# A change to a kernel

A Trainium2 kernel in raw Bass. Each change is traced through the code before it is run; then its result is given, and at the end why.

## The inputs

From the reference program:

~~~python
D_MODEL = 1024
BATCH = 1
SEQ = 128
DEPTH = 2
DEC_BATCH = 1
DEC_SEQ = 256
PAST_LEN = 128
GRID_W = 64
N_MOD = 6
EPS = 1e-6
POOL_WIDTH = 256
POOL_GROUPS = 4
POOL_GROUP_CH = POOL_WIDTH // POOL_GROUPS
POOL_WINDOWS = (2, 4, 8, 16)
SSD_WIDTH = 256
SSD_HEAD_DIM = 64
SSD_HEADS = SSD_WIDTH // SSD_HEAD_DIM
SSD_GROUPS = 2
SSD_STATE = 128
SSD_CONV = 5
SSD_CHUNK = 128
SSD_CONV_CH = SSD_WIDTH + 2 * SSD_GROUPS * SSD_STATE
ATT_HEADS = 4
ATT_HEAD_DIM = 64
ATT_QK = 2 * ATT_HEAD_DIM
ATT_V = 2 * ATT_HEAD_DIM
ATT_WIDTH = ATT_HEADS * ATT_V
Q_BLOCK = 128
ROPE_THETA = 10000.0
MIX_WIDTH = POOL_WIDTH + SSD_WIDTH + ATT_WIDTH
IN_COLS = POOL_WIDTH + SSD_WIDTH + SSD_CONV_CH + 2 * SSD_HEADS + 2 * ATT_HEADS * ATT_QK + ATT_HEADS * ATT_V
PEER_HEADS = 8
PEER_KEYS = 128
PEER_EXPERTS = PEER_KEYS * PEER_KEYS
PEER_TOPK = 16
PEER_QDIM = 256
PEER_HALF = PEER_QDIM // 2
PEER_BLOCK = 128
kernel_name = "hybrid_pool_ssd_diffattn_peer_dit_step"
~~~

The reference program's inputs, by name, type and shape:

~~~text
x_prompt: float32 [1, 128, 1024]
x_sample: float32 [1, 256, 1024]
cache_attn_k: float32 [1, 2, 128, 4, 128]
cache_attn_v: float32 [1, 2, 128, 4, 128]
state_ssd_fwd: float32 [1, 2, 4, 64, 128]
state_ssd_bwd: float32 [1, 2, 4, 64, 128]
c: float32 [1, 1024]
c_ctx: float32 [1024]
mod_w: float32 [2, 1024, 6144]
mod_b: float32 [2, 6144]
norm1_w: float32 [2, 1024]
norm2_w: float32 [2, 1024]
w_in: float32 [2, 1024, 2824]
pool_w: float32 [2, 4, 64, 64]
pool_scale: float32 [2, 256]
ssd_conv_w: float32 [2, 768, 5]
ssd_conv_b: float32 [2, 768]
ssd_A_log: float32 [2, 2, 4]
ssd_dt_bias: float32 [2, 2, 4]
ssd_D: float32 [2, 2, 4]
ssd_norm_w: float32 [2, 256]
attn_lambda: float32 [2, 4, 64]
attn_subln_w: float32 [2, 128]
w_out: float32 [2, 1024, 1024]
peer_wq: float32 [2, 1024, 2048]
peer_keys: float32 [2, 2, 8, 128, 128]
peer_u: float32 [2, 16384, 1024]
peer_v: float32 [2, 16384, 1024]
final_norm_w: float32 [1024]
~~~

## The kernel

This version passes the check below. Parts that the changes do not touch are left out, as marked.

~~~python
from contextlib import ExitStack
import numpy as np
import concourse.bass as bass
from concourse import mybir
ALU = mybir.AluOpType
ACT = mybir.ActivationFunctionType
F32 = mybir.dt.float32
U32 = mybir.dt.uint32
I32 = mybir.dt.int32
AX_X = mybir.AxisListType.X
P = 128
D = 1024
DB = D // P
DEPTH = 2
EPS = 1e-6
POOL_WINDOWS = (2, 4, 8, 16)
GRID_W = 64
# ... lines 18 to 22 left out
PEER_HEADS = 8
TOPK = 16
EXPERTS = 128 * 128
PICKS = PEER_HEADS * TOPK
CHUNK = 512
BANKS = 4
RING = 10
UNIT = 4
OTHER_TAPS = (0, 1, 3, 4)
LOT = 64
SHARE = 16
QUAD = 32
LENT_FROM, LENT_UNTIL = 16, 96
SCORED_FROM, BEGUN_UNTIL = 80, 16
TURNED_FROM, TURNED_UNTIL = 28, 40
LAG = 19
# ... lines 39 to 46 stand in the diff
RANK = 1024.0
LOWEST = -3.0e38
STEPS = 2 * DEPTH
# ... lines 50 to 53 left out
W_SLOTS = 2
W_PLACES = 5
BEHIND_PLACES = range(2 * DB * CHUNK // D, RING)
MOD_ROWS = 62
MOD_SUMS = {"first": [(0, j) for j in (2, 3, 0, 1)], "second": [(0, j) for j in (4, 5, 8, 9, 6, 7)],
            "next": [(1, j) for j in (2, 3, 0, 1, 4, 5, 8, 9, 6, 7, 10, 11)], "last": [(0, 10), (0, 11)]}
MOD_SUM_OF = {which: name for name, members in MOD_SUMS.items() for which in members}
# ... lines 61 to 64 left out
MOD_BESIDE = {"cum": [(1, 10)], "summed": [(1, 11), (0, 10)], "states": [(0, 11)]}
def mod_at(*points):
    return [which for point in points for which in MOD_AT[point]]
MOD_EARLY = mod_at("cum", "summed", "states", "scanned", ("head", 0), ("head", 1), ("head", 2))
MOD_LATE = mod_at("keys", "turned")
MOD_LAST = [which for point in ("cum", "summed", "states") for which in MOD_BESIDE[point]]
# ... lines 71 to 76 stand in the diff
def shape_constants():
    j, i = np.arange(P)[:, None], np.arange(P)[None, :]
# ... lines 79 to 89 left out
    row = (n // GRID_W).astype(np.float32)[:, None] * inv.astype(np.float32)
    col = (n % GRID_W).astype(np.float32)[:, None] * inv.astype(np.float32)
# ... lines 92 to 97 left out
    at, where = 0, {}
# ... lines 99 to 108 left out
    lat = np.concatenate(bands[:4], 1).astype(np.float32)
# ... lines 110 to 118 left out
    def after(self, name, *key):
        if not self.known:
            return self.sems[name], 1
        return self.sems[name], self.known[name, *key]
# ... lines 123 to 127 left out
def build_pass(nc, io, where, known):
    jobs, events = known or ({}, {})
    stack = ExitStack()
    with stack:
        def sb(name, cols, dt=F32, rows=P):
            return stack.enter_context(nc.sbuf_tensor(name, [rows, cols], dt))
        sems = {n: stack.enter_context(nc.semaphore(n)) for n in EVENTS}
        for n in range(BANKS):
# ... lines 136 to 142 stand in the diff
        mark, after = M.mark, M.after
        numbers = {}
        took = []
        x = [sb(f"x{t}", D) for t in range(3)]
        hn = [sb(f"hn{t}", D) for t in range(3)]
        mod_a, mod_b, mod_g1 = sb("mod_a", D), sb("mod_b", D), sb("mod_g1", D)
        mod_g2 = sb("mod_g2", D)
# ... lines 150 to 159 stand in the diff
        par = sb("par", 520)
# ... lines 161 to 167 stand in the diff
        acc = [stack.enter_context(nc.psum_tensor(f"acc{n}", [P, CHUNK], F32)) for n in range(2)]
        h_kept = stack.enter_context(nc.psum_tensor("h_kept", [P, D], F32))
# ... lines 170 to 173 left out
        quad = c("quads", 0, QUAD)
        tri = [c("tri", 0, P), c("tri", P, P)]
        mask = [c("mask", 0, P), c("mask", P, P)]
        def region(at, n):
            return work[:, at:at + n]
# ... lines 179 to 271 left out
        cond = sb("cond", DB * MOD_ROWS)
# ... lines 273 to 281 left out
        def dots_at(k, t):
# ... lines 283 to 292 stand in the diff
            n = len(numbers)
            numbers[key] = n
            if n >= BANKS:
                pe.wait_ge(sems["psum_taken", n % BANKS], n // BANKS)
            return psum[n % BANKS]
# ... lines 298 to 301 left out
        def made(*key):
            n = numbers.get(key, number(key))
            return sems["psum_full", n % BANKS], 1
# ... lines 305 to 311 left out
        class Step:
            def __init__(self, k):
                self.k, self.layer, self.s = k, k // 2, 1 - k % 2
                self.first = k % 2 == 0
                self.lat = self.s == 0
                self.T = 2 - self.s
                self.X = 2 * self.s
                self.N = P * self.T
# ... lines 320 to 325 stand in the diff
        chunks = []
        for st in steps:
# ... lines 328 to 362 left out
        def chunk_line(*key):
            return w_places[w_place[chunk_no[key]]][:, 0:DB * W_IN.get(key[0], (0, CHUNK))[1]]
        def chunk(*key):
            return chunk_line(*key).rearrange("p (b n) -> p b n", b=DB)
        def chunk_landed(*key):
            n = chunk_no[key]
            return w_landed[w_place[n]], 16 * w_filled[n]
        plans = gather_plans(steps)
        stream, after_step = [], {}
        for k, plan in enumerate(plans):
            for name, events in plan.items():
                if name is None:
                    after_step[k] = len(stream)
                for kind, ek, t, i in events:
                    if kind == "f":
                        stream.append((kind, ek, t, i))
                    elif kind in "uv":
                        stream += [(kind, ek, t, r) for r in range(i * UNIT, (i + 1) * UNIT)]
        first_v = next(key for key in stream if key[0] == "v")
        row_no = {key: n for n, key in enumerate(stream)}
        slots = [held[:, :] for held in rows]
        wide = {n: ring[:, n * D:(n + 2) * D] for n in range(0, RING, 2)}
        extra = []
        def spare(views, first, last):
            extra.append((range(len(slots), len(slots) + len(views)), first, last))
            slots.extend(views)
        def spare_line(line, n, first, last):
# ... lines 390 to 402 stand in the diff
        extra.append((range(in_left + 2, in_left + 8), scored[1], after_step[1]))
        extra.append((range(in_left + 2, in_left + 7), row_no["u", 2, 0, 0], begun))
        extra.append((range(in_all + 4, in_all + 8), scored[3], after_step[3]))
        lent_by_step = {2: after_step[1], 3: begun}
        lent = len(slots)
        lent_from, turned_from, lent_until, turned_until = {}, {}, {}, {}
        for k in (1, 3):
            beside_rows = ("u", k - 1, 0), ("v", k - 1, 0)
            lent_from[k], lent_until[k] = row_no[*beside_rows[0], LENT_FROM], row_no[*beside_rows[1], LENT_UNTIL]
            turned_from[k], turned_until[k] = row_no[*beside_rows[0], TURNED_FROM], row_no[*beside_rows[1], TURNED_UNTIL]
        spare([hn[2][:, :], mod_g2[:, :]], lent_from[1], lent_until[1])
# ... lines 414 to 420 stand in the diff
        for n in range(len(stream)):
            free = list(range(RING)) + [i for which, first, last in extra if first <= n < last for i in which]
            if stream[n][0] == "f":
# ... lines 424 to 428 left out
            slot_of.append(slot)
            held_before[n] = sorted({last_in[i] for i in taken_now if i in last_in})
            for i in taken_now:
# ... lines 432 to 438 stand in the diff
            dotted_before[key] = dotted
# ... lines 440 to 444 left out
        def sums_of(k, t):
            return used_after["f" if steps[k].lat else "v", k, t, PICKS - 1]
# ... lines 447 to 567 left out
        def _(pool):
            for n, (kind, k, t, r) in enumerate(stream):
                col = (steps[k].X + t) * PICKS
# ... lines 571 to 574 left out
                if kind == "v" and r == 0:
                    pool.wait_ge(*after("picked", k, t))
# ... lines 577 to 586 left out
                if n == lent_from[1]:
# ... lines 588 to 593 stand in the diff
                    pool.wait_ge(*after("h_kept", 2, 0))
                if n == turned_from[3]:
                    pool.wait_ge(*full("hT1", 3, 1, 1))
                for before in (stream[m] for m in held_before[n]):
                    pool.wait_ge(u_used if before[0] == "u" else v_used, used_after[before])
                at = idx if kind == "u" else vidx
                nc.gpsimd.indirect_dma_start(
                    row(kind, k, t, r)[0], None, io["peer_both" if kind == "f" else "peer_one"],
                    bass.IndirectOffsetOnAxis(ap=at[:, col + r:col + r + 1], axis=0))\
                    .then_inc(row_landed[slot_of[n]], 16)
        @block.tensor
        def _(pe):
            mm, tr = nc.tensor.matmul, nc.tensor.transpose
            def modulation(members):
                for layer, j in members:
                    whole = MOD_SUMS[MOD_SUM_OF[layer, j]]
                    pe.wait_ge(*chunk_landed("mod", layer, j))
# ... lines 611 to 637 left out
            def turn_rows(st):
                lane = slice(QUAD * st.layer, QUAD * st.layer + 8)
# ... lines 640 to 644 left out
            def widen_beside(st, i):
                if i == 1:
                    pe.wait_ge(*after("mod_whole", "next" if st.layer else "second"))
                if i in WIDEN_BEHIND:
                    vec, name, half = WIDEN_BEHIND[i]
# ... lines 650 to 655 left out
            def turn_h(st, which, only=None):
                name = ("hT1", "hT2")[which]
                for t in range(st.T) if only is None else (only,):
                    pe.wait_ge(*after(("h1", "h2")[which], st.k, t))
                    for half in range(2):
# ... lines 661 to 664 left out
                        ins.then_inc(*made(name, st.k, t, half))
            def project(st, name, n, slot=0, key=None, only=None):
                k = st.k
                key = key or (name, k)
                pe.wait_ge(*chunk_landed(*key))
                w = chunk(*key)
                for t in range(st.T) if only is None else (only,):
                    jk = (name, k, t)
                    p = job(pe, *jk)
                    for b in range(DB):
# ... lines 675 to 684 stand in the diff
                                 start=(b == 0), stop=(b == DB - 1))
                    ins.then_inc(*made("xb", st.k, bb))
            def tile_ahead(st):
# ... lines 688 to 694 stand in the diff
                yield "start"
# ... lines 696 to 698 left out
                if k:
                    turn_h(st, 0, behind)
# ... lines 701 to 722 stand in the diff
                p = job(pe, "cum", k)
# ... lines 724 to 729 left out
                ins.then_inc(*made("cum", k))
                for t in range(T):
                    if st.lat:
                        pe.wait_ge(*after("rope", k, t))
                    else:
                        pe.wait_ge(*taken("k", k, t))
                    for side in range(2):
# ... lines 737 to 740 left out
                        ins.then_inc(*made("qkT", k, t, side))
# ... lines 742 to 782 left out
                        add_groups(("next", "last")[t])
# ... lines 784 to 891 left out
                def key_scores(t, i):
# ... lines 893 to 898 left out
                    ins.then_inc(*made("ps", k, t, i))
                for b in range(16):
                    p = job(pe, "pq", k, b)
                    if b % 4 == 0:
                        pe.wait_ge(*chunk_landed("wq", k, b // 4))
# ... lines 904 to 906 left out
                    ins.then_inc(*made("pq", k, b))
                    if b in st.scores_at:
                        i = st.scores_at[b]
# ... lines 910 to 915 stand in the diff
                pe.wait_ge(*taken("pq", k, 15))
# ... lines 917 to 925 left out
            def spread_h(k, t, g):
                pe.wait_ge(u_used, dotted_before["f", k, t, g * QUAD])
# ... lines 928 to 935 left out
            def gather(kind, k, t, i):
# ... lines 937 to 941 left out
                if kind == "p":
                    if i == 0:
                        pe.wait_ge(*after("acc_free", *previous_tile(steps, k, t)))
                    pe.wait_ge(*after("vw", k, t, i))
                    for j in range(DUO):
                        r = i * DUO + j
# ... lines 948 to 954 stand in the diff
                if kind != "v":
                    return
                if i == 0 and ("v", k, t, 0) != first_v:
                    pe.wait_ge(*after("acc_free", *previous_tile(steps, k, t)))
                r = i * UNIT
                if r % SHARE == 0:
                    pe.wait_ge(*after("vw", k, t, r // SHARE))
                w = vw_of(k, t, r // SHARE)
                for pair in (0, 2):
# ... lines 964 to 966 left out
                    for half in range(2):
                        for j in (pair, pair + 1):
                            at = (r + j) % SHARE * QUAD
                            lane = QUAD * ((j + 2 * half) % 4)
                            ins = mm(acc[half][lane:lane + QUAD, :], w[:, at:at + QUAD],
                                     two[j - pair][0][:, half * CHUNK:(half + 1) * CHUNK], start=(r == 0), stop=(r + 4 == PICKS))
                            if half:
                                ins.then_inc(v_used, 1)
            run_beside(steps, plans, modulation_first, opening, tile_ahead, dense, gather)
        @block.scalar
        def _(act):
# ... lines 978 to 989 left out
            def widen_beside(st, i):
# ... lines 991 to 994 left out
                if i in WIDEN_BEHIND:
                    vec, name, half = WIDEN_BEHIND[i]
# ... lines 997 to 1007 left out
            def square(st, which, only=None):
                for t in range(st.T) if only is None else (only,):
# ... lines 1010 to 1018 left out
                    col = t + norm_at(st, which)
                    A(hn[st.X + t][:, :], x[st.X + t][:, :], ACT.Square, accum_out=ss[:, col:col + 1])\
                        .then_inc(*mark("ss", st.k, which, t))
            def turn_h(st, which, only=None):
# ... lines 1023 to 1025 left out
                for t in range(st.T) if only is None else (only,):
                    for half in range(2):
                        if which == 0:
                            act.wait_ge(*full(name, st.k, t, half))
# ... lines 1030 to 1032 left out
                            ins.then_inc(*take(name, st.k, t, half))
# ... lines 1034 to 1036 left out
            def tile_ahead(st):
                square(st, 0, 0)
                turn_h(st, 0, 0)
# ... lines 1040 to 1045 stand in the diff
                    square(st, 0, 1 if st.ahead else None)
                yield "start"
                if st.first:
                    carry(columns_of[:, :], bank("columns", st.layer)[:, 0:32], "columns", st.layer)
                yield "h"
                turn_h(st, 0, 1 if st.ahead else None)
# ... lines 1052 to 1062 stand in the diff
                yield "rope"
                for t in range(T):
                    carry(dtraw[:, 8 * t:8 * t + 8], bank("dt", k, t)[:, 0:8], "dt", k, t)
                act.wait_ge(*after("par_in", st.layer))
                if k in lent_by_step:
                    act.wait_ge(u_used, used_by("u", lent_by_step[k]))
                    act.wait_ge(v_used, used_by("v", lent_by_step[k]))
                for b in (4, 5):
                    middle_tap(st, b)
# ... lines 1072 to 1077 stand in the diff
                if st.first:
                    act.wait_ge(*after("par_in", st.layer))
# ... lines 1080 to 1082 left out
                act.wait_ge(*after("dt_abs", k))
                A(dt_u[:, 0:8 * T], dt_u[:, 0:8 * T], ACT.Exp, scale=-1.0).then_inc(*mark("dt_exp", k))
# ... lines 1085 to 1090 stand in the diff
                act.wait_ge(*after("nacs", k))
                A(cumsum[:, 0:24 * T], cumsum[:, 0:24 * T], ACT.Exp).then_inc(*mark("decays", k))
# ... lines 1093 to 1104 left out
                A(st.L.conv[:, :, 0:N], st.L.conv[:, :, 0:N], ACT.Silu).then_inc(*mark("conv", k))
                for t in range(T):
                    A(st.L.pz[t][:, 256:512], st.L.pz[t][:, 256:512], ACT.Silu).then_inc(*mark("silu_z", k, t))
# ... lines 1108 to 1188 left out
                if st.lat:
                    act.wait_ge(u_used, used_by("u", turned_until[k]))
                    act.wait_ge(v_used, used_by("v", turned_until[k]))
# ... lines 1192 to 1198 left out
                for b in range(16):
                    carry(st.L.pqT[:, b, 0:N], bank("pq", k, b)[:, 0:N], "pq", k, b)
# ... lines 1201 to 1206 stand in the diff
                    for i in range(0 if t else len(st.scores_at), 4):
                        if t and i == 0:
                            act.wait_ge(*after("picked", k, t - 1))
# ... lines 1210 to 1216 left out
            def gather(kind, k, t, i):
                if t == 0 and (kind, i) in (("v", (PICKS - SHARE) // UNIT), ("p", (PICKS - SHARE) // DUO)):
                    if k:
                        act.wait_ge(*after("x_new", k - 1, steps[k - 1].T - 1))
                    if not steps[k].lat:
                        act.wait_ge(v_used, used_by("v", lent_until[k + 1]))
                    widen(steps[k], 5, "mod_g2", mod_g2)
                if kind == "e":
                    at = dots_at(k, t) + i * DUO
                    act.wait_ge(u_used, dotted_before["f", k, t, (i + 1) * DUO - 1] + 1)
                    A(dots[:, at:at + DUO], dots[:, at:at + DUO], ACT.Gelu_apprx_tanh).then_inc(*mark("gelu", k, t, i))
# ... lines 1228 to 1236 left out
        def _(dve):
            V = nc.vector
            done = [0]
            def d(ins):
                done[0] += 1
                ins.then_inc(sems["v_step"], 1)
            def settle():
                dve.wait_ge(sems["v_step"], done[0])
# ... lines 1245 to 1269 left out
            def add_rows(name):
                layer = MOD_SUMS[name][0][0]
                lane = of_layer(layer)
# ... lines 1273 to 1290 left out
            def modulate(st, which, only=None):
                name = ("h1", "h2")[which]
                for t in range(st.T) if only is None else (only,):
                    dve.wait_ge(*after("ss", st.k, which, t))
                    col = t + norm_at(st, which)
# ... lines 1296 to 1324 left out
            def by_group(make, to, at):
                for j in range(4):
                    for m in range(4):
                        make(to[QUAD * m:QUAD * (m + 1), at + j * QUAD:at + (j + 1) * QUAD], j, m)
# ... lines 1329 to 1332 left out
            def choose(st, t, part=None):
# ... lines 1334 to 1355 left out
                best_p, packed_p, place, passed, half_p = (a[:, picks] for a in (st.L.best_p, st.L.packed_p, st.L.place,
# ... lines 1357 to 1419 left out
                bv = st.L.best_v.rearrange("p (h k) -> p h k", h=PEER_HEADS)
# ... lines 1421 to 1426 left out
                d(V.tensor_reduce(e_sum, bv, AX_X, ALU.add))
# ... lines 1428 to 1449 stand in the diff
                        dve.wait_ge(*taken("q", k, t))
# ... lines 1451 to 1459 left out
                        d(V.tensor_tensor(q3, q3, c("cos", 64 * t, 64).unsqueeze(1).broadcast_to([P, 16, 64]), ALU.mult))
                        settle()
                        V.tensor_tensor(st.L.qk[t], st.L.qk[t], st.L.rope_tmp, ALU.add).then_inc(*mark("rope", k, t))
# ... lines 1463 to 1468 stand in the diff
                    pr = lam_in.rearrange("p (a b) -> p a b", a=4)
# ... lines 1470 to 1513 left out
                V.tensor_tensor(dta[:, 0:n].rearrange("p (t h) -> p t h", h=8), dv.rearrange("p (t h) -> p t h", h=8),
                                a_log.unsqueeze(1).broadcast_to([P, T, 8]), ALU.mult).then_inc(*mark("dta", k))
# ... lines 1516 to 1518 left out
                for j in OTHER_TAPS:
                    for b in range(CONV_BLOCKS):
# ... lines 1521 to 1524 left out
                        else:
# ... lines 1526 to 1531 stand in the diff
                cs = cumsum[:, 0:24 * T].rearrange("p (t n) -> p t n", t=T)
# ... lines 1533 to 1542 left out
                for s in range(2):
                    t = s if st.lat else 0
                    dve.wait_ge(*taken("xbn", k, t))
                    V.tensor_tensor(st.L.xw[:, s * 256:(s + 1) * 256].rearrange("p (h n) -> p h n", h=4),
                                    st.L.nat[t][:, 0:256].rearrange("p (h n) -> p h n", h=4),
                                    dt_tmp[:, 8 * t + 4 * s:8 * t + 4 * s + 4].unsqueeze(2).broadcast_to([P, 4, 64]),
                                    ALU.mult).then_inc(*mark("xw", k, s))
# ... lines 1550 to 1557 left out
                    V.tensor_tensor(st.L.enter1, st.L.enter1, bank("st", k)[:, :], ALU.add).then_inc(*take("st", k))
# ... lines 1559 to 1634 left out
                for t in range(T):
# ... lines 1636 to 1646 left out
                            yield ("part", t)
# ... lines 1648 to 1653 stand in the diff
                            pass
# ... lines 1655 to 1665 left out
            def share(k, t, q):
                if q >= 2:
                    dve.wait_ge(v_used, used_after["v", k, t, (q - 1) * SHARE - 1])
                elif ("v", k, t, 0) != first_v:
                    dve.wait_ge(v_used, sums_of(*previous_tile(steps, k, t)))
                spread_out = [P, SHARE, QUAD]
                V.tensor_tensor(vw_of(k, t, q).rearrange("p (g t) -> p g t", t=QUAD),
                                quad.unsqueeze(1).broadcast_to(spread_out),
                                wv[:, q * SHARE:(q + 1) * SHARE].unsqueeze(2).broadcast_to(spread_out), ALU.mult)\
                    .then_inc(*mark("vw", k, t, q))
# ... lines 1676 to 1690 stand in the diff
                n = st.X + t
                col = n * PICKS
                if kind == "h":
# ... lines 1694 to 1701 stand in the diff
                    held, landed, count = row("f", k, t, i)
                    dve.wait_ge(landed, count)
                    at = dots_at(k, t) + i
                    V.tensor_tensor_reduce(held[:, 0:D], held[:, 0:D], h_kept[:, :], 1.0, 0.0, ALU.mult, ALU.add,
                                           dots[:, at:at + 1]).then_inc(u_used, 1)
                elif kind == "m":
                    weigh(k, t, i)
                elif kind == "u":
# ... lines 1710 to 1713 left out
                    for r in range(i * UNIT, (i + 1) * UNIT):
                        held, landed, count = row("u", k, t, r)
                        dve.wait_ge(landed, count)
                        V.tensor_tensor_reduce(held, held, h_kept[:, :], 1.0, 0.0, ALU.mult, ALU.add,
                                               dots[:, dots_at(k, t) + r:dots_at(k, t) + r + 1]).then_inc(u_used, 1)
                elif kind == "g":
# ... lines 1720 to 1731 stand in the diff
                    share(k, t, i)
                elif kind == "x":
                    dve.wait_ge(v_used, sums_of(k, t))
# ... lines 1735 to 1764 left out
def previous_tile(steps, k, t):
    if t:
        return k, t - 1
    return k - 1, steps[k - 1].T - 1
# ... lines 1769 to 1780 stand in the diff
    names += [(("head", i), 6) for i in range(T * ATT_HEADS)]
# ... lines 1782 to 1788 stand in the diff
        names += [(("exp", t), 2)]
    return names
BESIDE_CHOICE = {("choose", 0, 0): "u0", ("choose", 0, 1): "u1", ("choose", 0, 2): "u2", ("choose", 0, 3): "u3",
# ... lines 1792 to 1814 left out
        before = (st.k, *divmod(n - 1, DUOS))
# ... lines 1816 to 1826 left out
EARLY = 30
def spread(plan, names, events):
    whole, so_far, done = sum(w for _, w in names), 0.0, 0
    for name, weight in names:
        so_far += weight
        upto = int(len(events) * so_far / whole + 1e-6)
        plan.setdefault(name, [])
        plan[name] = plan[name] + events[done:upto]
        done = max(done, upto)
def gather_plans(steps):
    plans, left = [], []
    for k in range(len(steps) + 1):
        names = pauses_of(steps[k]) if k < len(steps) else []
        labels = [name for name, _ in names]
        plan = {}
        def part(first, last):
            return names[labels.index(first):labels.index(last) + 1]
        if k and k < len(steps) and steps[k].T == 2:
            beside = beside_latent(steps[k - 1], steps[k].early)
            plan = {name: beside.get(name, []) for name in labels}
            left = events_two(steps[k])
            plan["exp", 1] = plan["exp", 1] + left[:EARLY]
            left = left[EARLY:]
        elif k and k < len(steps):
            ends = [n + 1 for n, event in enumerate(left) if event[0] == "p"]
# ... lines 1852 to 1857 stand in the diff
            plan[None] = left
        else:
            plan = {name: [("u", 0, 0, int(word[1:])) for word in text.split()] for name, text in BESIDE_CHOICE.items()}
            left = []
# ... lines 1862 to 1865 left out
def run_beside(steps, plans, modulation_first, opening, tile_ahead, dense, gather):
    def work(st):
        following = steps[st.k + 1] if st.k + 1 < len(steps) else None
        ahead = opening(following) if following and following.early else None
# ... lines 1870 to 1879 left out
    for k, plan in enumerate(plans):
        def beside(name):
            for event in plan.get(name, []):
                gather(*event)
        if k < len(steps):
            seen = []
            for name in work(steps[k]):
                seen.append(name)
# ... lines 1888 to 1894 stand in the diff
    at, parts = 0, []
    for width in widths:
        part = w[:, :, at:at + width].reshape(DEPTH, DB, P, width)
# ... lines 1898 to 1900 left out
def laid_out(inputs):
# ... lines 1902 to 1907 left out
    mod_norms = np.ones((2, 56, CHUNK), np.float32)
# ... lines 1909 to 1920 left out
    cond = np.zeros((P, DB, MOD_ROWS), np.float32)
# ... lines 1922 to 1944 left out
    for name, shape in OUTPUTS.items():
# ... lines 1946 to 1961 left out
~~~

## The check

Each version is built for the chip and then run in the instruction-level simulator with its race detector on. The run must end, and the outputs must be finite and agree with the reference within bounds. A version can fail by a data race, a semaphore race, a deadlock, NaN or inf, wrong values, a read of memory that it has not written, or a refusal by the build. The simulator fills memory that was never written with NaN and refuses most reads of bytes that still belong to an earlier tile.

## Change 1, to the kernel above

~~~diff
--- before.py
+++ after.py
@@ -39,8 +39,10 @@
 GAP = 3
 DUO = 2
 DUOS = PICKS // DUO
-VW_DUOS = SHARE // DUO
+VW_DUOS = 3
 BESIDE_CHOOSING, BEHIND_CONTEXT = 13, 10
+LENT_ROW, LEFT_ROWS = 8, 12
+BESIDE_AHEAD = 2, 3
 CELLS = ((0, 1, 16), (1, 1, 8), (2, 2, 5), (4, 4, 3), (8, 8, 1))
 PACKED = sum(rows * columns for _, rows, columns in CELLS)
 NEG = -1e30
@@ -71,6 +73,7 @@
 PARTS = ((0, 4), (4, 8))
 WIDEN_BEHIND = {1: (2, "mod_g1", 0), 2: (2, "mod_g1", 1), 3: (4, "mod_a", 0), 4: (4, "mod_a", 1), 5: (3, "mod_b", 0), 6: (3, "mod_b", 1)}
 WQ_POINTS = (3, 7, 11, 13)
+WQ_HALVES = (1, 5, 9)
 SCORES_BEHIND = {True: {5: 0, 9: 1, 13: 2}, False: {}}
 SCORES_FIRST = {5: 0, 7: 1}
 W_IN = {"pz": (0, 512), "xb0": (512, 512), "xb1": (1024, 264), "q": (1288, 512), "k": (1800, 512), "v": (2312, 512)}
@@ -136,7 +139,7 @@
             sems["psum_full", n] = stack.enter_context(nc.semaphore(f"psum_full{n}"))
             sems["psum_taken", n] = stack.enter_context(nc.semaphore(f"psum_taken{n}"))
         w_landed = [stack.enter_context(nc.semaphore(f"w_landed{n}")) for n in range(W_PLACES)]
-        row_landed = [stack.enter_context(nc.semaphore(f"row_landed{n}")) for n in range(RING + W_SLOTS * DB * CHUNK // D + 38)]
+        row_landed = [stack.enter_context(nc.semaphore(f"row_landed{n}")) for n in range(RING + W_SLOTS * DB * CHUNK // D + 42)]
         u_used = stack.enter_context(nc.semaphore("u_used"))
         v_used = stack.enter_context(nc.semaphore("v_used"))
         M = Marks(sems, events)
@@ -150,10 +153,11 @@
         wring = [sb(f"wring{n}", DB * CHUNK) for n in range(W_SLOTS)]
         ring = sb("ring", RING * D)
         rows = [ring[:, n * D:(n + 1) * D] for n in range(RING)]
-        vw = [sb(f"vw{n}", SHARE * QUAD) for n in range(2)]
-        work = sb("work", 18200)
+        lent_line = sb("lent_line", 2 * D)
+        vw = [lent_line[:, n * SHARE * QUAD:(n + 1) * SHARE * QUAD] for n in range(2)]
+        work = sb("work", 18480)
         mod_rows = sb("mod_rows", CHUNK)
-        mod_norms = sb("mod_norms", 2 * CHUNK)
+        mod_norms = lent_line[:, D:2 * D]
         mod_norm = [mod_norms[:, n * CHUNK:(n + 1) * CHUNK] for n in range(2)]
         n_const = sum(n for _, n in where.values())
         const = sb("const", n_const)
@@ -161,7 +165,7 @@
         small = sb("small", 96)
         idx = sb("idx", 3 * PICKS, U32)
         vidx = sb("vidx", 3 * PICKS, U32)
-        gates = sb("gates", 3 * PICKS)
+        context_gates = sb("gates", PICKS)
         dots = sb("dots", 2 * PICKS)
         wv = sb("wv", PICKS)
         psum = [stack.enter_context(nc.psum_tensor(f"psum{n}", [P, CHUNK], F32)) for n in range(BANKS)]
@@ -283,10 +287,12 @@
             return (sum(st.T for st in steps[:k]) + t) % 2 * PICKS
         def vw_of(k, t, q):
             return vw[q % 2]
-        def vw_duo(i):
-            at = i % VW_DUOS * DUO * QUAD
-            return vw[0][:, at:at + DUO * QUAD]
+        def vw_duo(k, t, i):
+            at = 2 * PICKS + (t * DUOS + i) % VW_DUOS * DUO * QUAD
+            return cond[:, at:at + DUO * QUAD]
         def gates_of(k, t):
+            return cond[:, t * PICKS:(t + 1) * PICKS] if steps[k].lat else context_gates[:, :]
+        def grouped_gates_of(k, t):
             at = (steps[k].X + t) * PICKS
             return idx[:, at:at + PICKS].bitcast(F32)
         def job(pe, *key):
@@ -320,6 +326,7 @@
                 self.NK = self.N + (P if self.lat else 0)
                 self.early = k == 1
                 self.ahead = k == 3
+                self.halved = k == 2
                 self.scores_at = SCORES_BEHIND[self.lat] if k else SCORES_FIRST
                 self.L = layouts[k]
         steps = [Step(k) for k in range(STEPS)]
@@ -390,13 +397,14 @@
             for i in range(0, n - 1, 2):
                 wide[len(slots) + i] = line[:, i * D:(i + 2) * D]
             spare([line[:, i * D:(i + 1) * D] for i in range(n)], first, last)
-        spare_line(region(10288, 3 * D), 3, after_step[STEPS - 3], after_step[STEPS - 2])
-        spare_line(region(10288 + 3 * D, 4 * D), 4, after_step[STEPS - 3], row_no["u", STEPS - 2, 0, 0])
-        spare_line(region(2 * D, 8 * D), 8, after_step[STEPS - 2], row_no["u", STEPS - 2, 0, 0])
+        left_from = after_step[STEPS - 2] + LEFT_ROWS
+        spare_line(region(10288, 4 * D), 4, after_step[STEPS - 3], after_step[STEPS - 2])
+        spare_line(region(10288 + 4 * D, 4 * D), 4, after_step[STEPS - 3], row_no["u", STEPS - 2, 0, 0])
+        spare_line(region(2 * D, 8 * D), 8, left_from, row_no["u", STEPS - 2, 0, 0])
         for held in wring:
             spare_line(held, DB * CHUNK // D, row_no["f", STEPS - 1, 0, 0], len(stream))
-        spare_line(region(0, 16 * D), 16, after_step[STEPS - 1], len(stream))
-        in_beside, in_left, in_all = RING, RING + 7, RING + 7 + 8 + W_SLOTS * DB * CHUNK // D
+        spare_line(region(0, 18 * D), 18, after_step[STEPS - 1], len(stream))
+        in_beside, in_left, in_all = RING, RING + 8, RING + 8 + 8 + W_SLOTS * DB * CHUNK // D
         scored = {k: row_no["v", k - 1, 0, SCORED_FROM] for k in (1, 3)}
         begun = row_no["u", 2, 0, BEGUN_UNTIL]
         extra.append((range(in_beside, in_beside + 2), scored[1], after_step[1]))
@@ -414,7 +422,11 @@
         spare([hn[0][:, :], hn[1][:, :]], turned_from[1], turned_until[1])
         extra.append((range(lent, lent + 2), lent_from[3], lent_until[3]))
         extra.append((range(lent + 2, lent + 4), turned_from[3], turned_until[3]))
-        spare([mod_norms[:, :]], lent_from[3], len(stream))
+        line_from = {k: row_no["f", k, 0, LENT_ROW] for k in (1, 3)}
+        spare_line(lent_line, 2, line_from[1], row_no["u", 2, 0, 0])
+        line = range(len(slots) - 2, len(slots))
+        extra.append((line[1:], lent_from[3], row_no["f", 3, 0, 0]))
+        extra.append((line, line_from[3], len(stream)))
         slot_of, held_before, filled, last_in, landings = [], {}, {}, {}, {}
         def last_held(i):
             return last_in.get(i, -2 if i in BEHIND_PLACES else -1)
@@ -432,7 +444,7 @@
                 last_in[i] = n
             landings[slot] = filled[n] = landings.get(slot, 0) + 1
         left_by = {after_step[STEPS - 3]: ("picked", STEPS - 3, 1),
-                   after_step[STEPS - 2]: ("picked", STEPS - 2, 0),
+                   left_from: ("picked", STEPS - 2, 0),
                    after_step[STEPS - 1]: ("picked", STEPS - 1, 1)}
         dotted, summed, used_after, dotted_before = 0, 0, {}, {}
         for key in stream:
@@ -588,6 +600,10 @@
                     pool.wait_ge(*after("h_kept", 0, 0))
                 if n == turned_from[1]:
                     pool.wait_ge(*full("hT1", 1, 1, 1))
+                for k_line in (1, 3):
+                    if n == line_from[k_line]:
+                        pool.wait_ge(v_used, sums_of(k_line - 1, 0))
+                        pool.wait_ge(*after("mod_whole", "next"))
                 if n == lent_from[3]:
                     pool.wait_ge(*after("mod_whole", "next"))
                     pool.wait_ge(*after("x_new", 1, 1))
@@ -675,10 +691,25 @@
                         ins = mm(p[:, 0:n], st.L.hT[0][:, b, t * P:(t + 1) * P], w[:, b, slot:slot + n],
                                  start=(b == 0), stop=(b == DB - 1))
                     ins.then_inc(*made(*jk))
+            def project_halves(st, name, n, point):
+                if not st.halved:
+                    project(st, name, n)
+                    return
+                k = st.k
+                pe.wait_ge(*chunk_landed(name, k))
+                w = chunk(name, k)
+                p = job(pe, name, k, 0)
+                for b in range(DB):
+                    if b == DB // 2:
+                        yield ("half", point)
+                    ins = mm(p[:, 0:n], st.L.hT[0][:, b, 0:P], w[:, b, 0:n], start=(b == 0), stop=(b == DB - 1))
+                ins.then_inc(*made(name, k, 0))
             def conv_project(st, blocks, key):
                 pe.wait_ge(*chunk_landed(*key))
                 w = chunk(*key)
                 for i, bb in enumerate(blocks):
+                    if st.halved and i == 2:
+                        yield ("half", 4)
                     p = job(pe, "xb", st.k, bb)
                     for b in range(DB):
                         ins = mm(p[:, 0:st.N], w[:, b, i * P:(i + 1) * P], st.L.hT[0][:, b, 0:st.N],
@@ -688,7 +719,9 @@
                 turn_h(st, 0, 0)
                 pe.wait_ge(*taken("hT1", st.k, 0, 1))
                 project(st, "q", CHUNK, only=0)
+                yield ("ahead", 0)
                 project(st, "k", CHUNK, only=0)
+                yield ("ahead", 1)
             def opening(st):
                 k, T = st.k, st.T
                 behind = 1 if st.ahead else None
@@ -701,22 +734,28 @@
                 if st.early:
                     modulation(MOD_AT["turned"])
                 pe.wait_ge(*taken("hT1", k, T - 1, 1))
-                project(st, "q", CHUNK, only=behind)
+                if st.halved:
+                    yield from project_halves(st, "q", CHUNK, 0)
+                else:
+                    project(st, "q", CHUNK, only=behind)
                 yield ("in", 0)
-                project(st, "k", CHUNK, only=behind)
+                if st.halved:
+                    yield from project_halves(st, "k", CHUNK, 1)
+                else:
+                    project(st, "k", CHUNK, only=behind)
                 yield ("in", 1)
             def dense(st):
                 k, T, N = st.k, st.T, st.N
-                project(st, "v", CHUNK)
+                yield from project_halves(st, "v", CHUNK, 2)
                 yield ("in", 2)
                 yield "rope"
                 project(st, "dt", 8, slot=256, key=("xb1", k))
-                conv_project(st, range(4, 6), ("xb1", k))
+                yield from conv_project(st, range(4, 6), ("xb1", k))
                 yield ("in", 3)
-                conv_project(st, range(4), ("xb0", k))
+                yield from conv_project(st, range(4), ("xb0", k))
                 yield ("in", 4)
                 yield "dt"
-                project(st, "pz", CHUNK)
+                yield from project_halves(st, "pz", CHUNK, 5)
                 yield ("in", 5)
                 modulate_at(st, "cum")
                 modulation_beside(st, "cum")
@@ -910,6 +949,8 @@
                         pe.wait_ge(*taken("pq", k, 4 * i + 3))
                         pe.wait_ge(*after("keys_in", k))
                         key_scores(0, i)
+                    if st.halved and b in WQ_HALVES:
+                        yield ("wq half", WQ_HALVES.index(b))
                     if b in WQ_POINTS:
                         yield ("wq", WQ_POINTS.index(b))
                 modulate_at(st, "keys")
@@ -948,7 +989,7 @@
                         g, held = r // QUAD, row("f", k, t, r)[0]
                         for half in range(2):
                             lane = QUAD * ((g + 2 * half) % 4)
-                            ins = mm(acc[half][lane:lane + QUAD, :], vw_duo(i)[:, j * QUAD:(j + 1) * QUAD],
+                            ins = mm(acc[half][lane:lane + QUAD, :], vw_duo(k, t, i)[:, j * QUAD:(j + 1) * QUAD],
                                      held[:, D + half * CHUNK:D + (half + 1) * CHUNK],
                                      start=(r % QUAD == 0), stop=(r % QUAD == QUAD - 1))
                         ins.then_inc(v_used, 1)
@@ -1040,6 +1081,7 @@
                 act.wait_ge(*after("newv", st.layer))
                 for name, where_to in (("q", 0), ("k", 512)):
                     carry(st.L.qk[0][:, where_to:where_to + 512], bank(name, st.k, 0)[:, :], name, st.k, 0)
+                    yield ("ahead", where_to // 512)
             def opening(st):
                 k, T = st.k, st.T
                 if k:
@@ -1052,11 +1094,15 @@
                 if k and st.lat:
                     act.wait_ge(*after("newv", st.layer))
                 for name, where_to in (("q", 0), ("k", 512)):
+                    if st.halved:
+                        yield ("half", where_to // 512)
                     for t in (1,) if st.ahead else range(T):
                         carry(st.L.qk[t][:, where_to:where_to + 512], bank(name, k, t)[:, :], name, k, t)
                     yield ("in", where_to // 512)
             def dense(st):
                 k, T, N = st.k, st.T, st.N
+                if st.halved:
+                    yield ("half", 2)
                 for t in range(T):
                     carry(st.L.v_nat[t], bank("v", k, t)[:, :], "v", k, t)
                 yield ("in", 2)
@@ -1072,6 +1118,8 @@
                     carry(st.L.xraw[:, b, 2:2 + N], bank("xb", k, b)[:, 0:N], "xb", k, b)
                 yield ("in", 3)
                 for b in range(4):
+                    if st.halved and b == 2:
+                        yield ("half", 4)
                     middle_tap(st, b)
                     carry(st.L.xraw[:, b, 2:2 + N], bank("xb", k, b)[:, 0:N], "xb", k, b)
                 yield ("in", 4)
@@ -1085,6 +1133,8 @@
                 act.wait_ge(*after("dt_sum", k))
                 A(dt_u[:, 32:32 + 8 * T], dt_u[:, 16:16 + 8 * T], ACT.Ln).then_inc(*mark("dt_ln", k))
                 yield "dt"
+                if st.halved:
+                    yield ("half", 5)
                 for t in range(T):
                     carry(st.L.pz[t], bank("pz", k, t)[:, :], "pz", k, t)
                 yield ("in", 5)
@@ -1201,6 +1251,8 @@
                     if b in st.scores_at:
                         i = st.scores_at[b]
                         carry(st.L.scores[:, i * 512:(i + 1) * 512], bank("ps", k, 0, i)[:, :], "ps", k, 0, i)
+                    if st.halved and b in WQ_HALVES:
+                        yield ("wq half", WQ_HALVES.index(b))
                     if b in WQ_POINTS:
                         yield ("wq", WQ_POINTS.index(b))
                 for t in range(T):
@@ -1428,22 +1480,30 @@
                 settle()
                 d(V.reciprocal(e_sum, e_sum))
                 settle()
-                V.tensor_tensor(gates[:, at:at + PICKS].rearrange("p (h k) -> p h k", h=PEER_HEADS), bv,
+                if k == 1 and t == 0:
+                    dve.wait_ge(*after("mod_used", *MOD_LAST[-1]))
+                V.tensor_tensor(gates_of(k, t).rearrange("p (h k) -> p h k", h=PEER_HEADS), bv,
                                 e_sum.unsqueeze(2).broadcast_to([P, PEER_HEADS, TOPK]), ALU.mult)\
                     .then_inc(*mark("picked", k, t))
                 dve.wait_ge(*after("picked", k, t))
                 yield ("exp", t)
             def tile_ahead(st):
                 modulate(st, 0, 0)
+                yield ("ahead", 0)
+                yield ("ahead", 1)
             def opening(st):
                 yield "start"
                 if st.k:
                     modulate(st, 0, 1 if st.ahead else None)
                 yield "h"
-                yield ("in", 0)
-                yield ("in", 1)
+                for i in range(2):
+                    if st.halved:
+                        yield ("half", i)
+                    yield ("in", i)
             def dense(st):
                 k, T, N = st.k, st.T, st.N
+                if st.halved:
+                    yield ("half", 2)
                 yield ("in", 2)
                 if st.lat:
                     for t in range(T):
@@ -1463,6 +1523,8 @@
                         dve.wait_ge(*after("rope", k, t))
                 yield "rope"
                 yield ("in", 3)
+                if st.halved:
+                    yield ("half", 4)
                 yield ("in", 4)
                 if st.first:
                     dve.wait_ge(*after("par_in", st.layer))
@@ -1526,6 +1588,8 @@
                             d(ins)
                     settle()
                 yield "dt"
+                if st.halved:
+                    yield ("half", 5)
                 yield ("in", 5)
                 dve.wait_ge(*full("cum", k))
                 cp = bank("cum", k)[:, 0:24 * T].rearrange("p (t n) -> p t n", t=T)
@@ -1648,6 +1712,8 @@
                     modulate(st, 1, t)
                     yield ("mid", t)
                 for i in range(4):
+                    if st.halved and i < len(WQ_HALVES):
+                        yield ("wq half", i)
                     yield ("wq", i)
                     if st.lat and i:
                         for _ in best_keys(st, 0, i - 1, i):
@@ -1676,15 +1742,15 @@
             def weigh(k, t, i):
                 at, place = dots_at(k, t) + i * DUO, slice(i * DUO, (i + 1) * DUO)
                 dve.wait_ge(*after("gelu", k, t, i))
-                d(V.tensor_tensor(wv[:, place], dots[:, at:at + DUO], gates_of(k, t)[:, place], ALU.mult))
-                settle()
-                if i >= VW_DUOS:
-                    dve.wait_ge(v_used, used_after["f", k, t, (i - VW_DUOS + 1) * DUO - 1])
+                d(V.tensor_tensor(wv[:, place], dots[:, at:at + DUO], grouped_gates_of(k, t)[:, place], ALU.mult))
+                settle()
+                if t * DUOS + i >= VW_DUOS:
+                    t_before, i_before = divmod(t * DUOS + i - VW_DUOS, DUOS)
+                    dve.wait_ge(v_used, used_after["f", k, t_before, (i_before + 1) * DUO - 1])
                 else:
-                    dve.wait_ge(v_used, sums_of(*previous_tile(steps, k, t)) if t == 0 else
-                                used_after["f", k, t - 1, PICKS - (VW_DUOS - 1 - i) * DUO - 1])
+                    dve.wait_ge(v_used, sums_of(*previous_tile(steps, k, 0)))
                 spread_out = [P, DUO, QUAD]
-                V.tensor_tensor(vw_duo(i).rearrange("p (g t) -> p g t", t=QUAD), quad.unsqueeze(1).broadcast_to(spread_out),
+                V.tensor_tensor(vw_duo(k, t, i).rearrange("p (g t) -> p g t", t=QUAD), quad.unsqueeze(1).broadcast_to(spread_out),
                                 wv[:, place].unsqueeze(2).broadcast_to(spread_out), ALU.mult).then_inc(*mark("vw", k, t, i))
             def gather(kind, k, t, i):
                 st = steps[k]
@@ -1694,8 +1760,8 @@
                     if i == 0:
                         dve.wait_ge(*after("picked", k, t))
                         settle()
-                        by_group(lambda out, j, m: d(V.tensor_copy(out, gates[QUAD * j:QUAD * (j + 1), col + m:col + PICKS:4])),
-                                 gates_of(k, t), 0)
+                        by_group(lambda out, j, m: d(V.tensor_copy(out, gates_of(k, t)[QUAD * j:QUAD * (j + 1), m:PICKS:4])),
+                                 grouped_gates_of(k, t), 0)
                         settle()
                     dve.wait_ge(*after("h_spread", k, t, i))
                 elif kind == "f":
@@ -1720,12 +1786,13 @@
                     dve.wait_ge(u_used, used_after["u", k, t, (i + 1) * LOT - 1])
                     dve.sem_inc(*mark("act_done", k, t, i))
                 elif kind == "w":
-                    at, sums_at = col + i * LOT, dots_at(k, t) + i * LOT
+                    sums_at = dots_at(k, t) + i * LOT
                     dve.wait_ge(*after("gelu", k, t, i))
                     settle()
                     regroup(lambda out, j, m: d(V.tensor_tensor(out, dots[QUAD * j:QUAD * (j + 1),
                                                                           sums_at + m:sums_at + LOT:4],
-                                                                gates[QUAD * j:QUAD * (j + 1), at + m:at + LOT:4],
+                                                                gates_of(k, t)[QUAD * j:QUAD * (j + 1),
+                                                                               i * LOT + m:(i + 1) * LOT:4],
                                                                 ALU.mult)), wv, i * LOT, LOT)
                     settle()
                 elif kind == "s":
@@ -1769,12 +1836,14 @@
 def pauses_of(st):
     T = st.T
     names = []
+    def by_half(half, whole, weight):
+        return [(half, weight / 2), (whole, weight / 2)] if st.halved else [(whole, weight)]
+    def in_half(i, weight):
+        return by_half(("half", i), ("in", i), weight * T)
     if not st.early:
-        names += [("start", 0), ("h", 5 * T)]
-        names += [(("in", i), w * T) for i, w in enumerate((10, 7))]
-    names += [(("in", 2), 7 * T), ("rope", 0)]
-    names += [(("in", i), w * T) for i, w in ((3, 4.5), (4, 7))]
-    names += [("dt", 4), (("in", 5), 7 * T), ("conv", 7), ("xw", 9)]
+        names += [("start", 0), ("h", 5 * T)] + in_half(0, 10) + in_half(1, 7)
+    names += in_half(2, 7) + [("rope", 0), (("in", 3), 4.5 * T)] + in_half(4, 7)
+    names += [("dt", 4)] + in_half(5, 7) + [("conv", 7), ("xw", 9)]
     for t in range(T):
         names += [(("decay", t), 3), (("segs", t), 0), (("mixed", t), 7), (("seg", t), 7)]
     names += [("y", 3)]
@@ -1782,7 +1851,9 @@
     names += [("ends", 0), ("wo", 9)]
     for t in range(T):
         names += [(("part", t), 7 if t == 0 else 5), (("mid", t), 7 if t == 0 else 5)]
-    names += [(("wq", i), (10 if i == 0 else 7) * T) for i in range(4)]
+    for i in range(3):
+        names += by_half(("wq half", i), ("wq", i), (10 if i == 0 else 7) * T)
+    names += [(("wq", 3), 7 * T)]
     for t in range(T):
         names += [(("ps", t), 6)]
         names += [(("choose", t, i), w) for i, w in enumerate((15, 10, 9, 5, 8, 3, 5, 10))]
@@ -1852,6 +1923,10 @@
             dots, most = ends[-1 - BESIDE_CHOOSING - BEHIND_CONTEXT], ends[-1 - BEHIND_CONTEXT]
             spread(plan, part(names[0][0], ("wq", 3)), left[:dots])
             spread(plan, part(("ps", 0), ("exp", 0)), left[dots:most])
+            for i, duos in enumerate(BESIDE_AHEAD):
+                upto = ends[-1 - BEHIND_CONTEXT + sum(BESIDE_AHEAD[:i + 1])]
+                plan["ahead", i] = left[most:upto]
+                most = upto
             plan[None] = left[most:]
             left = []
         elif k:
@@ -1888,7 +1963,8 @@
                 beside(name)
             assert seen == [n for n, _ in pauses_of(steps[k])], seen
         if k + 1 < len(steps) and steps[k + 1].ahead:
-            tile_ahead(steps[k + 1])
+            for name in tile_ahead(steps[k + 1]):
+                beside(name)
         beside(None)
 PLAIN = ["x_prompt", "x_sample", "cache_attn_v", "final_norm_w"]
 def by_chunks(w, widths):
~~~

### Trace

1. The diff, in order.
- Constants: `VW_DUOS` 8→3; `LENT_ROW`, `LEFT_ROWS`, `BESIDE_AHEAD`, `WQ_HALVES` are new.
- `row_landed` gains 4.
- `vw` and `mod_norms` become halves of `lent_line`; `work` 18200→18480.
- `gates` shrinks to 128 columns; latent gates and `vw_duo` move into `cond`; the grouped gates keep their place in `idx`.
- `halved` for k=2.
- Row slots: lines of 4, 4, 8, 18, and `lent_line` as 2; `left_from`; new Pool waits.
- PE, ACT and DVE: half pauses and `ahead` pauses.
- `choose`: a wait on `mod_used`. `weigh`: new reuse waits. "h" and "w": new gate views.
- `pauses_of`, `gather_plans`, `run_beside`: weights and events for the new names.

2. Sizes. `lent_line` is 2048 columns and replaces 2×512 + 1024 = 2048. `work` grows 280 columns, `gates` shrinks 256: net +24 columns, 96 bytes per partition. The full total cannot be formed and the growth is small. 10288 + 8·1024 = 18480 and 18·1024 = 18432 both fit `work`. `cond` has 8·62 = 496 columns; gates take 0..255 and `vw_duo` 256 + 3·64 = 448. It fits.

3. Slot numbers. Ring 0–9, lines 10–13, 14–17, 18–25, wring 26–33, all-line 34–51, then 2+2+2, ending at 57. `in_left` = 18 and `in_all` = 10+8+8+8 = 34 agree. Semaphores: 10+8+42 = 60, enough. Closed.

4. Does `cond` get overwritten while TensorE still needs it? The first write is the `choose` gate write; for k=1, t=0 it waits `after("mod_used", *MOD_LAST[-1])`, which is (0, 11) at "states". The other lists run at step 0 or in the early opening ("turned"). The line that marks `mod_used` is left out. The modulation sums "next" and "last" are added ahead of choosing, so later PE reads of `cond` are not visible. `weigh` for k=1 follows `choose` on the DVE queue. No printed line breaks this.

5. `vw_duo` with three places. First trips (t=0, i=0,1,2) wait `sums_of(*previous_tile(steps, k, 0))`. Trip i=3 waits row (0+1)·2−1 = 1 of duo 0, which used place 0; 3 % 3 = 0. At t=1, i=0: flat 64, place 1; it waits flat 61, place 1, rows 122–123. At t=1, i=63: flat 127, place 1, waits flat 124, place 1. PE increments `v_used` once per row after both halves, so the count covers the read. In k=3 the first three wait for all of step 2's sums, later than every step 1 read.

6. Can the shorter ring deadlock at the tile change? `p`(1,0) waits `acc_free` of tile 0, given by DVE's "x". `weigh`(1,3) needs `p`(1,0). A stall needs "x" for tile 0 to come after four weighs of tile 1. The event order is partly left out; the printed `divmod(n - 1, DUOS)` points to a lag of one duo. Nothing printed places four weighs first.

7. `lent_line` in step 1. From row f,1,0,8 Pool waits `v_used` for `sums_of(0, 0)`, so PE has finished with `vw`; the DVE writes precede those reads. It also waits `mod_whole` "next". Could "last" still read `mod_norms`? Its sum is before `choose(1,0)` on DVE; rows of f need indices from that choice. The index wait is left out, but without it the passing kernel's f rows would lack their indices. The step 0 v rows precede f row 8 in the stream, so Pool waits on nothing behind itself.

8. Return of `lent_line`. `share(2,0,q)` for q=0 and q=1 waits `sums_of(1,1)`: all f rows consumed, DVE dot first and PE matmul after. Between `lent_from[3]` and row f,3,0,0 only `line[1:]` is lent, columns 1024..2047, disjoint from `vw`. From f,3,0,8 the whole line waits `sums_of(2,0)`. `wide` names the pair. Closed.

9. `left_from`. Remaining p duos after `ends[-6]` are 59..63, so at most 10 f rows follow `after_step[2]`. `LEFT_ROWS` is 12, so `left_from` lies past `row_no["u", 2, 0, 0]`: the 8-row line's window is empty. But `in_left + 2..6` opens at row u,2,0,0, before the `picked(2,0)` wait at `left_from`. Can a DMA then land on choosing scratch?

10. Test of step 9. DVE reaches `picked(2,0)` before the "ahead" events; the last ten duos' p events, roughly twenty f rows, come after. Wide slots then: ring 5, lines 10–17 4, `lent_line` 1, ten at most. The last f rows therefore reuse slots whose earlier rows are consumed after `picked(2,0)` in DVE order, and `held_before` makes Pool wait for that. Row u,2,0,0 is issued later on the same queue, so it is ordered behind the choice through those waits.

11. f rows issued for the "ahead" pauses may use 10288..14383 while `tile_ahead` writes `qk[0]`. The old version lent 2048..10239 and 13360..17455 during and after that write; f rows live there then too. This points to `qk[0]` below 2048. Columns 17456..18479 are newly lent beside step 2, whose scratch appears to stop at 10288; the layouts are left out. `left_by` waits `picked(1,1)` first.

12. Pauses. k=2 sequence: start, h, half 0, in 0, half 1, in 1, half 2, in 2, rope, in 3, half 4, in 4, dt, half 5, in 5. PE: `project_halves` points 0, 1, 2, 5; `conv_project(range(4, 6))` has no i=2, `range(4)` yields half 4. ACT and DVE yield the same order. wq: b=1,3,5,7,9,11,13 gives half, wq alternately, then wq 3; DVE matches. The assertion on `seen` holds.

13. A half pause leaves an accumulation open in a `psum` bank while p matmuls write `acc`. The Trainium skill's PSUM page says `first_mm` clears bits in its own bank only; the banks differ. ACT performs its "half" gelu events before the carry that waits for that job, so no cycle arises.

14. Gates. `context_gates` serves steps 0 and 2, one tile each; "w" of step 0 precedes `choose` of step 2 on DVE. Latent gates are read by "h" (with `settle()`) before step 3 rewrites them. "w" uses `i * LOT + m`, the old `at` less `col`, matching the smaller view.

15. Weighing. No fault follows from the printed lines. The riskiest new access is the latent gates and `vw_duo` in `cond`, closed by `dve.wait_ge(*after("mod_used", *MOD_LAST[-1]))`; next is the early opening of the left slots, closed by `held_before`. The left-out layouts and event order keep some doubt; the forecast is a pass.

Verdict before the run: it passes the check (chance of passing: 71 in 100).

### Result

The version failed with a data race.

~~~text
RaceCondition: Single-core race (core 0)
WRITE(work) without proper synchronization with prior op WRITE(work) which is DVE instruction #2272, but this WRITE is only synchronized with DVE instructions through #2271.
Prior Instruction I-14040 : DVE TENSOR_TENSOR_REDUCE wait:S[row_landed10]>=432 out=[dt.float32@work_set+10288:[[18480, 128], [1, 1024]], dt.float32@dots_set+109:[[256, 128], [1, 1]]] in=[dt.float32@work_set+10288:[[18480, 128], [1, 1024]], dt.float32@h_kept_set:[[1024, 128], [1, 1024]], 0, 1] isa_opcode=174 verify=True op_name=TENSOR_TENSOR_REDUCE rd1_en=True subdim=0 shape=CustomDveShape.TTSS imm2=0.0 row=1 perf_max=0 stateful=False 
Current Instruction I-10070 : ACT Activation wait:S[psum_full2]>=69 out=[dt.float32@work_set+10776:[[18480, 128], [1, 128]]] in=[dt.float32@psum2_set:[[512, 128], [1, 128]], dt.float32@columns_of_set:[[32, 128], [1, 1]], dt.float32@columns_of_set+4:[[32, 128], [1, 1]], 0] func=ActivationFunctionType.Identity 
~~~

## Trying a fix

The prior line is DVE's dot of f row 109 of tile (1, 1) in slot 10, work columns 10288 to 11311; the current line is ACT's scaled copy to 10776, likely `tile_ahead`'s `turn_h` for step 3. ACT is ordered after DVE #2271, likely through `modulate`; the dot is #2272. The change puts the `"ahead"` events before `plan[None]`, but `after_step[k]` is still taken at `None`. So `after_step[2]` moved past those rows, and slots 10 to 13 stay lent while `tile_ahead` writes there. The repair must close them before the first `"ahead"` event. Taking `after_step` there also mends `left_from`: 12 rows now count from before the ahead rows, so the window of slots 18 to 25 is no longer empty. An ACT wait alone would not keep later rows off the new data.

~~~diff
--- before.py
+++ after.py
@@ -379,6 +379,6 @@
         for k, plan in enumerate(plans):
             for name, events in plan.items():
-                if name is None:
-                    after_step[k] = len(stream)
+                if name in (("ahead", 0), None):
+                    after_step.setdefault(k, len(stream))
                 for kind, ek, t, i in events:
                     if kind == "f":
~~~

Rows from the first ahead event on can no longer take slots 10 to 13, as before the change; every earlier dot precedes `modulate` on DVE. Eight wide pairs remain. `left_from` now falls among the last f rows, and its wait for `picked(2, 0)` needs only rows issued earlier, so no cycle appears. Slots 14 to 17 stay lent up to column 18479, and the layouts there are left out: that and a hidden second fault are the remaining risks. Chance of passing: 86 in 100.

The patched version passed the check.

The run confirms the cause: with `after_step[2]` taken at `("ahead", 0)` the check passes, though nothing was run on a chip. It cures the fault, giving up slots 10 to 13 for ahead rows. "as before the change" is false for slot 13: its columns 13360 to 14383 stayed lent. A row just before the marker likely has its PE read behind `tile_ahead`; only slot choice spares it, so an earlier end is safer.

## Why change 1 failed

The rule is that a lent region must be closed to rows whose landing, reads or in-place writes are not ordered before its owner's next write there, and an engine's queue order protects only what stands ahead of the handover. It comes from the code's own windows: a row takes a slot only while `first <= n < last`.

Before the change every event past `most` went to `plan[None]`, which runs after `tile_ahead`, so the row number taken at `None` also marked the handover of 10288 to 13359.

A chip could be harmed: the architecture page of the Trainium skill calls unsynced concurrent access to the same memory a real hazard. A fetched row or step 3's transposed activations could be corrupted. That the write at 10776 is the turn for step 3 is inferred from its inputs, a `psum` bank and `columns_of`; the body of ACT's `turn_h` and the layout of `hT[0]` are left out.

The trace in hindsight. The forecast of a pass was wrong. Step 11 reached the place: it noted that rows for the "ahead" pauses may use 10288 to 14383 while `tile_ahead` runs. It then tested only `qk[0]`, the target of the carries, and closed on the old version's other lent ranges, 2048 to 10239 and 13360 to 17455. Those say nothing of 10288 to 13359, the very range the old code took back at `after_step[STEPS - 2]`.

ACT's `tile_ahead` also calls `turn_h(st, 0, 0)`, and PE reads `st.L.hT[0]`; that write was never considered. The change keeps the expression that closes the window but moves the row it names. Asking why this window alone closed there would have shown the risk. Step 15 then ranked the accesses in `cond` and the left slots as the riskiest, and so passed over the one that failed.

Step 9 remarked that the window of the 8-row line was empty. That was a second sign that the marker had moved; in the patched version `left_from` counts from before the ahead rows.

To carry over. When a change inserts events ahead of a marker such as `after_step[k]`, re-check each lent window that ends at that marker against every write the owner makes before it, the transposes as well as the carries.
